# A change to a kernel

A Trainium2 kernel in raw Bass. Each change is traced through the code before it is run; then its result is given, and at the end why.

## The inputs

From the reference program:

~~~python
D_MODEL = 1024
BATCH = 1
SEQ = 256
DEPTH = 1
MEM_LEN = 256
HEAD_DIM = 64
MIX_WIDTH = D_MODEL
DA_WIDTH = MIX_WIDTH // 2
SB_WIDTH = MIX_WIDTH - DA_WIDTH
DA_HEADS = DA_WIDTH // (2 * HEAD_DIM)
DA_V = 2 * HEAD_DIM
SB_HEADS = SB_WIDTH // HEAD_DIM
DA_Q_COLS = DA_HEADS * 2 * HEAD_DIM
DA_K_COLS = DA_HEADS * 2 * HEAD_DIM
DA_V_COLS = DA_HEADS * DA_V
SB_COLS = SB_HEADS * HEAD_DIM
IN_COLS = DA_Q_COLS + DA_K_COLS + DA_V_COLS + 3 * SB_COLS
ROT_DIM = HEAD_DIM // 4
ROPE_THETA = 500000.0
X_HEADS = 4
X_HEAD_DIM = D_MODEL // X_HEADS
D_FF = 4 * D_MODEL
Q_BLOCK = 128
EPS = 1e-6
ROPE_THETA_2 = 10000.0
NORM_EPS = 1e-6
NEG = -1e30
NSA_HEADS = 12
NSA_KV_GROUPS = 3
NSA_HPG = NSA_HEADS // NSA_KV_GROUPS
CMP_BLOCK = 32
CMP_STRIDE = 16
CMP_HIDDEN = 256
SLC_BLOCK = 64
SLC_TOPK = 16
WIN_SIZE = 512
SLC_Q_BLOCK = 64
WIN_Q_BLOCK = 128
DIL_PAIRS = ((128, 1), (512, 4), (2048, 16))
DIL_GROUPS = len(DIL_PAIRS)
DIL_HPG = 4
DIL_HEADS = DIL_GROUPS * DIL_HPG
def setup_inputs(seed=0):
    out = dict(first_inputs(seed))
    for name, value in second_inputs(seed + 1).items():
        if name != "x":
            out[name + "_2"] = value
    return out
def setup_inputs(seed=0):
    import zlib
    import numpy as np
    out = dict(_drawn_inputs(seed))
    spreads = {}
    factors = {'lambda_k1': 3.127,
     'lambda_q2': 3.306,
     'g_subln': 4.834,
     'g_cross': 8.0,
     'g_mem': 8.0,
     'g_mlp': 3.211,
     'norm1_g_2': 7.557,
     'q_norm_a_2': 8.0,
     'k_norm_cmp_2': 8.0,
     'k_norm_slc_2': 8.0,
     'k_norm_win_2': 8.0,
     'cmp_k_pos_2': 5.913,
     'q_norm_b_2': 8.0,
     'k_norm_b_2': 8.0,
     'norm2_g_2': 8.825,
     'cmp_v_pos_2': 6.064}
    for name, (base, spread) in spreads.items():
        noise = np.random.default_rng([zlib.crc32(name.encode()), seed]).standard_normal(out[name].shape)
        drawn = base * np.exp(spread * noise) if base else spread * noise
        out[name] = __import__('jax').numpy.asarray(drawn.astype(out[name].dtype))
    for name, factor in factors.items():
        out[name] = (out[name] * factor).astype(out[name].dtype)
    return out
~~~

## The kernel

This version passes the check below. Parts that the changes do not touch are left out, as marked.

~~~python
import math
from contextlib import ExitStack
import numpy as np
import concourse.bass as bass
from concourse import mybir
D = 1024
S = 256
P = 128
NT = S // P
KT = D // P
HD = 64
EPS = 1e-6
# ... lines 13 to 24 left out
C_INV = 636
# ... lines 26 to 29 left out
def constants():
# ... lines 31 to 36 left out
    inv = np.power(f(10000.0), -np.arange(32, dtype=f) / f(32)).astype(f)
    for t in range(NT):
        ang = (np.arange(t * P, t * P + P, dtype=f)[:, None] * inv[None, :]).astype(f)
# ... lines 40 to 45 left out
    ang = ((16 * np.arange(CMP_N) + 31).astype(f)[:, None] * inv[None, :]).astype(f)
# ... lines 47 to 58 left out
def build(nc, a, out):
# ... lines 60 to 62 left out
    with ctx:
# ... lines 64 to 81 left out
        PS = ctx.enter_context(nc.psum_tensor("ps", [P, 4096], f32))
# ... lines 83 to 87 left out
        def bank(b, n=1):
            return PS[:, 512 * b:512 * (b + n)]
# ... lines 90 to 133 left out
        coef = small(4)
# ... lines 135 to 213 left out
        pv_done = sem("pv_done")
        post_done = sem("post_done")
# ... lines 216 to 362 left out
        units = []
        for t, hs in [(0, (0, 1)), (0, (2, 3)), (1, (0,)), (1, (1,)), (1, (2,)), (1, (3,))]:
            w = P * (t + 1)
            segs = []
            for c in range(2):
                for hh in hs:
# ... lines 369 to 372 left out
            units.append(dict(kind="diff", t=t, hs=hs, w=w, segs=segs, pr=pr1, mask=(w - P, maskb(C_CAUS, P))))
        U_X = len(units)
        for hh in range(4):
            qk = [[(qxT[:, 256 * k + P * t:256 * k + P * t + P], kmT[:, 256 * k:256 * k + 256])
                   for k in (2 * hh, 2 * hh + 1)] for t in range(NT)]
            units.append(dict(kind="cross", hs=(hh,), w=256, segs=[dict(qk=x) for x in qk], pr=pr1))
        U_A = len(units)
        for t in range(NT):
            w = P * (t + 1)
            n = 4 if t == 0 else 2
            for u in range(12 // n):
                hs = tuple(range(n * u, n * u + n, 2)) + tuple(range(n * u + 1, n * u + n, 2))
                segs = []
                for hh in hs:
                    r = slice(64 * (hh % 2), 64 * (hh % 2) + 64)
                    g = hh // 4
                    segs.append(dict(
                        row=r.start, qk=[(qbT[r, 256 * (hh // 2) + P * t:256 * (hh // 2) + P * t + P],
                             kbT[r, 256 * (hh // 2):256 * (hh // 2) + w])],
                        v=[u2[:, k, VB + 64 * hh:VB + 64 * hh + 64] for k in range(t + 1)], vw=64))
                units.append(dict(kind="dil", t=t, hs=hs, w=w, segs=segs, pr=pr2,
                                  mask=(0, maskb(C_DIL + 384 * (hs[0] // 4) + P * t, w))))
        U_N = len(units)
        for t in range(NT):
            w = P * (t + 1)
            for u, branches in [(u, (0, 1)) for u in range(6)] if t == 0 else [(u, (b,)) for u in range(6) for b in range(2)]:
                hs = (2 * u, 2 * u + 1)
                segs = []
                for hh in hs:
                    r = slice(64 * (hh % 2), 64 * (hh % 2) + 64)
                    g = hh // 4
                    for b in branches:
                        vcol, kc = (VS, VW)[b], 768 * b + 256 * g
                        segs.append(dict(
                            row=r.start, qk=[(qT[r, 256 * (hh // 2) + P * t:256 * (hh // 2) + P * t + P], kT[r, kc:kc + w])],
                            v=[u2[:, k, vcol + 64 * g:vcol + 64 * g + 64] for k in range(t + 1)], vw=64))
                units.append(dict(kind="nsa", t=t, hs=hs, w=w, segs=segs, pr=pr2, branches=branches,
                                  mask=(w - P, maskb(C_CAUS, P))))
        NU = len(units)
        for u in units:
            if u["kind"] in ("diff", "nsa"):
                u["own_mask"] = mbf[:, 3 * P - u["w"]:3 * P]
            if u["kind"] == "dil":
                u["own_mask"] = u["mask"][1]
            if u["kind"] == "cross":
                u["own_mask"] = None
            u["pv"] = u["segs"][:len(u["hs"])] if u["kind"] == "diff" else u["segs"]
            u["blocks"] = len(u["pv"]) * u["w"] // P
        dil_den, dil_nm = small(24), small(24)
        def den_of(n):
            u = units[n]
            if u["kind"] == "dil":
                b, k = 12 * u["t"] + u["hs"][0], len(u["segs"])
                return [x[:, b:b + k].rearrange("p (s r) -> p r s", r=2) for x in (dil_den, dil_nm)]
            k = len(u["segs"])
            return [x[:, 4 * n:4 * n + k].rearrange("p (r s) -> p r s", r=2) for x in (den, nmx)]
        gate_cols = [QB, QB + 512, QB + 1024, QA]
        def z_bank(j):
            return bank(4 + 2 * (j % 2), 2).rearrange("p (h x) -> p h x", h=2)[:, :, 0:384]
        def sb_cols(x, half):
            return x[0][:, 1024 + 512 * half:1536 + 512 * half]
        def ya_cols(x, t):
            return x[0][:, 0:1024].rearrange("p (k u) -> p k u", u=S)[:, :, P * t:P * t + P]
        ya_tile = bank(3).rearrange("p (k u) -> p k u", u=P)
        def cross_scores(n):
            return bank(4 + n % 2).rearrange("p (t x) -> p t x", t=NT)
        def cross_out(x, n):
            return x[0][:, 512 * (n - U_X):512 * (n - U_X) + 512]
# ... lines 441 to 446 stand in the diff
        def scores_of(n):
            if n >= U_A:
                m = group_of[n]
                b, c = 4 - 4 * (m % 2), 256 * GROUPS[m].index(n)
            else:
                b, c = 4 - 2 * (n % 2), 0
            half = bank(b, 2).rearrange("p (r x) -> p r x", r=2)[:, :, c:c + 256]
            return half.rearrange("p r (s w) -> p r s w", w=units[n]["w"])
        FILLS = [(1, 10), (1, 14), (1, MLP1 + 14),
                 (0, MLP1 + 16), (1, IN2 + 13), (0, IN2 + 15)]
        def fill_view(n, z):
            buf = FILLS[n][0]
            if n in (1, 5):
                return XB[buf].rearrange("p (k z u) -> p k z u", z=2, u=S)[:, :, z, :]
            return (XH, XL)[z][buf].rearrange("p (k u) -> p k u", u=S)
        def up_rows(x):
            return x.rearrange("p (c u) -> p c u", u=S)
        GAINS = {0: g_cross, 1: g_mlp, 2: g_one, 5: g_two}
        def fill_src(n):
            return h if n in GAINS else xn
        def raw_wait(eng, n):
            eng.wait_ge(raw_loaded[n % 3], 16 * (n // 3 + 1))
        TABLES_AT = {IN2: (0, 1), IN2 + 5: (2,), IN2 + 7: (3, 4)}
        block = ctx.enter_context(nc.Block())
        @block.sync
        def _(sp):
            sp.dma_start(packed, a["gT"]).then_inc(gT_loaded, 16)
            sp.dma_start(xT[:, 0:1024], a["xT"][:, 0:1024]).then_inc(xT_loaded[0], 16)
            misc = []
            for n, name in enumerate(("lambda_q1", "lambda_q2", "lambda_k1", "lambda_k2")):
                misc.append((lamv[:, 64 * n:64 * n + 64], a[name][0].partition_broadcast(P)))
            misc.append((gsub, a["g_subln"][0].rearrange("(p o) -> p o", o=1)))
            for n, name in enumerate(("q_norm_a_2", "k_norm_slc_2", "k_norm_win_2", "q_norm_b_2",
                                      "k_norm_b_2", "k_norm_cmp_2")):
                misc.append((gq[:, 64 * n:64 * n + 64], a[name][0].partition_broadcast(P)))
            for n, name in enumerate(("cmp_k_pos_2", "cmp_v_pos_2")):
                misc.append((vecs[16 * n:16 * n + 16, :], a[name][0].rearrange("(t q) d -> t (q d)", q=2)))
            for n, name in enumerate(("cmp_k_w2_2", "cmp_v_w2_2")):
                misc.append((w2sb[:, n, :, :], a[name][0].rearrange("(k p) n -> p k n", p=P)))
            lambdas, misc = misc[0:4], misc[4:]
            for n, (src, size, s) in enumerate(halves):
                if n in W1_AT:
                    sp.wait_ge(norm_used, 4)
                    sp.wait_ge(tb_done, 16)
                    for dst, kv, k0, nk in W1_PARTS[2 * W1_AT.index(n):2 * W1_AT.index(n) + 2]:
                        src1 = a[kv][0].rearrange("(k p) n -> p k n", p=P)[:, k0:k0 + nk, :]
                        sp.dma_start(dst, src1).then_inc(w1_loaded, 16)
                if n == 36:
                    sp.dma_start(gbuf[0][:, :], a["g_final"].partition_broadcast(P)).then_inc(gain_loaded, 16)
                if n >= 3:
                    if n in (3, 4):
                        sp.wait_ge(lo_first, 2 * (n - 2))
                    elif n - 3 == RAW_W1:
                        sp.wait_ge(raw_used, 1)
                    else:
                        sp.wait_ge(lo_done, los(n - 3))
                    if n in (5, 7, 8):
                        sp.wait_ge(lo_first, {5: 5, 7: 6, 8: 7}[n])
                dst = RAW[n % 3][:, 0:size].rearrange("p (k n) -> p k n", k=src.shape[1])
                if n < 3:
                    sp.dma_start(dst[:, 0:2, :], src[:, 0:2, :]).then_inc(raw_part[n], 16)
                    dst, src = dst[:, 2:4, :], src[:, 2:4, :]
                sp.dma_start(dst, src).then_inc(raw_loaded[n % 3], 16)
                if n == 0:
                    sp.dma_start(xT[:, 1024:2048], a["xT"][:, 1024:2048]).then_inc(xT_loaded[1], 16)
                if n == 3:
                    sp.dma_start(h[:, :, :], a["x"].rearrange("o (t p) d -> p (o t) d", p=P)).then_inc(x_loaded, 16)
# ... lines 514 to 588 left out
        def _(act):
            chain = [0]
            def link(ins):
                chain[0] += 1
                ins.then_inc(act_step, 1)
                act.wait_ge(act_step, chain[0])
# ... lines 595 to 643 left out
            def exps(n):
                u = units[n]
                dn, nm = den_of(n)
                act.wait_ge(mx_done, (GROUPS[group_of[n]][-1] if n >= U_A else n) + 1)
# ... lines 648 to 651 left out
                for i in range(last + 1):
                    c = slice(u["w"] * i, u["w"] * i + u["w"])
                    dst = u["pr"][n % 2][:, c]
                    if u["kind"] == "diff" and i // per == 1:
# ... lines 656 to 900 left out
            for n in range(U_A, NU):
                exps(n)
                if n - U_A in (1, 2):
                    hi(IN2 + 12, n - U_A - 1)
                if n - U_A in (14, 15):
                    hi(IN2 + 13, n - U_A - 14)
                if n - U_A == 23:
# ... lines 908 to 926 left out
        def _(dve):
# ... lines 928 to 931 left out
            def link(ins):
                chain[0] += 1
                ins.then_inc(dve_step, 1)
                dve.wait_ge(dve_step, chain[0])
# ... lines 936 to 1110 left out
                sn = bc(sc[:, 0].unsqueeze(2), [P, NT, 8, 8])
                cs = bc(sc[:, 1].unsqueeze(2), [P, NT, 8, 8])
                link(V.tensor_tensor(tmp[0], x1, cs, ALU.mult))
                link(V.tensor_tensor(tmp[1], x2, sn, ALU.mult))
                link(V.tensor_tensor(tmp[2], x2, cs, ALU.mult))
                link(V.tensor_tensor(tmp[3], x1, sn, ALU.mult))
                link(V.tensor_tensor(x1, tmp[0], tmp[1], ALU.subtract))
                V.tensor_tensor(x2, tmp[2], tmp[3], ALU.add).then_inc(qk_ready, 1)
            dve.wait_ge(rope_sin, 1)
            rope1(u_qa)
            evac(2, u_va, rows=rstd_n[:, 0:2])
            dve.wait_ge(cst_loaded, 16)
            rstd_diagonal(0)
            dve.wait_ge(qk_ready, 1)
            rope1(u_ka)
            dve.wait_ge(lam_loaded, 4 * 16)
            link(V.tensor_tensor(lamp, lamv[:, 0:128], lamv[:, 128:256], ALU.mult))
            V.tensor_reduce(lams, lamp.rearrange("p (a c) -> p a c", a=2), AX.X, ALU.add).then_inc(lam_arg, 1)
            take_rstd(bank(6))
            evac(3, qsT, 0.125, rb=True)
            for x, dst, scale in ((0, qaT, 0.125), (1, kaT, 1.0)):
                for b in range(2):
                    tb_take(lambda src: V.tensor_scalar(dst[:, 512 * b:512 * b + 512], src, scale, None, ALU.mult))
            dve.wait_ge(msk_loaded, 16)
            V.memset(mbf[:, P:2 * P], 0.0)
            V.tensor_copy(mbf[:, 2 * P:], msk).then_inc(masks_ready, 1)
            V.tensor_copy(identb, ident).then_inc(masks_ready, 1)
            dve.wait_ge(memT_loaded, 16)
            split_x(1, memT, 0, 4)
            evac(4, ksT, 1.0, rb=True)
            row_scale(1)
            split_x(1, memT, 4, 8)
            broadcast_rstd(1, bank(7), rBm)
            evac(5, u_vs, rows=rstd_n[:, 0:2])
            def maxima(n, u):
                sc, nm, per = scores_of(n), den_of(n)[1], len(u["segs"]) // 2
                if u["own_mask"] is None:
                    V.tensor_reduce(nm, sc, AX.X, ALU.max, negate=True).then_inc(mx_done, 1)
                    return
                for r in range(2):
                    for k in range(per):
                        x = V.tensor_tensor_reduce(sc[:, r, k, :], sc[:, r, k, :], u["own_mask"], -1.0, 3.0e38,
                                                   ALU.add, ALU.min, nm[:, r, k:k + 1])
                x.then_inc(mx_done, 1)
            def unit_loop(n0, n1, post, hook, early=lambda i: None, before=lambda n, u: None):
                for i in range(n0, n1 + 2):
                    if i < n1:
                        u = units[i]
                        dve.wait_ge(sc_done, i + 1)
                        maxima(i, u)
                    if n0 <= i - 1 < n1:
                        u = units[i - 1]
                        if u["kind"] == "diff":
                            combine(i - 1, u)
                        early(i)
                        dve.wait_ge(tr_done, i)
                        if i - 1 >= 2:
                            dve.wait_ge(pv_done, i - 2)
                        c = slice(0, P * u["blocks"])
                        V.tensor_copy(u["pr"][2 + (i - 1) % 2][:, c], bank(6)[:, c]).then_inc(pt_done, 1)
                    if i - 2 >= n0:
                        before(i - 2, units[i - 2])
                        dve.wait_ge(pv_done, i - 1)
                        post(i - 2, units[i - 2])
                    hook(i)
            def group_loop(post, hook, early, before):
                for i in range(U_A, NU + 3):
# ... lines 1178 to 1185 stand in the diff
                        u = units[n]
                        dve.wait_ge(tr_done, n + 1)
# ... lines 1188 to 1193 stand in the diff
                        post(i - 3, units[i - 3])
                    hook(i)
            def combine(n, u):
                dve.wait_ge(ex_done, n + 1)
                nh, w = len(u["hs"]), u["w"]
                dn = den_of(n)[0]
                p = u["pr"][n % 2]
                link(V.reciprocal(coef[:, 0:nh], dn[:, 1]))
                for s in range(nh):
                    V.tensor_scalar(coef[:, 2 + s:3 + s], coef[:, s:s + 1], nlam, dn[:, 0, s:s + 1],
                                    ALU.mult, ALU.mult).then_inc(dve_step, 1)
                chain[0] += nh
                dve.wait_ge(dve_step, chain[0])
                for s in range(nh):
                    p0, p1 = p[:, w * s:w * s + w], scores_of(n)[:, 1, s, :]
                    x = V.scalar_tensor_tensor(p0, p1, coef[:, 2 + s:3 + s], p0, ALU.mult, ALU.add)
                x.then_inc(diff_done, 1)
                dve.wait_ge(diff_done, n + 1)
            def post_diff(n, u):
                nh = len(u["hs"])
                dn = den_of(n)[0]
                link(V.reciprocal(dn[:, 1], dn[:, 0]))
                y = xn[:, u["t"], P * u["hs"][0]:P * u["hs"][0] + P * nh].rearrange("p (h d) -> p h d", d=P)
                V.tensor_tensor(y, bank(7)[:, 0:P * nh].rearrange("p (h d) -> p h d", d=P),
                                bc(dn[:, 1].unsqueeze(2), [P, nh, P]), ALU.mult).then_inc(ya_part, 1)
                dve.wait_ge(ya_part, n + 1)
                for s in range(nh):
                    c = 512 * u["t"] + P * (u["hs"][0] + s)
                    x = V.scalar_tensor_tensor(sq1[:, c:c + P], bank(7)[:, P * s:P * s + P], dn[:, 1, s:s + 1],
                                               y[:, s], ALU.mult, ALU.mult)
                x.then_inc(post_done, 1)
                dve.wait_ge(post_done, n + 1)
            def early_diff(i):
                if i == 2:
                    V.tensor_copy(tri2, cst[:, C_TRI:C_TRI + 256]).then_inc(tri_ready, 1)
                    evac(6, kmT[:, 0:1024], 1.0, rb=True, rB=rBm)
            def hook_diff(i):
                if i == 7:
                    evac(7, kmT[:, 1024:2048], 1.0, rb=True, rB=rBm)
            dve.wait_ge(misc_loaded, 11 * 16)
            link(V.tensor_scalar(gsub, gsub, 1.0 - LAM_INIT, None, ALU.mult))
            dve.wait_ge(lam_exp, 1)
            link(V.tensor_tensor(nlam, lame[:, 1:2], lame[:, 0:1], ALU.subtract))
            link(V.tensor_scalar(nlam, nlam, -LAM_INIT, None, ALU.add))
            unit_loop(0, U_X, post_diff, hook_diff, early_diff)
            ya = xn[:, :, 0:512]
            V.tensor_reduce(ss_s, sq1.rearrange("p (s c) -> p s c", c=P), AX.X, ALU.add).then_inc(sub_sq, 1)
            def sub_norm():
                dve.wait_ge(sub_y0, 1)
                newton(rs_s, ss_s, y0_s, P)
                yv = ya.rearrange("p t (h c) -> p t h c", c=P)
                rv = rs_s.rearrange("p (t h) -> p t h", t=NT)
                V.tensor_tensor(yv, yv, bc(rv.unsqueeze(3), [P, NT, 4, P]), ALU.mult).then_inc(ya_ready, 1)
            def ya_to_lo(t):
                dve.wait_ge(ya_hi, t + 1)
                V.scalar_tensor_tensor(ya_cols(XL, t), ya_tile, gsub, ya_cols(XH, t).bitcast(f32),
                                       ALU.mult, ALU.subtract).then_inc(ya_lo, 1)
            def sb_to_lo(half):
                dve.wait_ge(sb_hi, half + 1)
                V.tensor_tensor(sb_cols(XL, half), bank(2), sb_cols(XH, half).bitcast(f32),
                                ALU.subtract).then_inc(sb_lo, 1)
            for half in range(2):
                if half == 1:
                    sb_to_lo(0)
                    ya_to_lo(0)
                for j in (2 * half, 2 * half + 1):
                    dve.wait_ge(z_ln, j + 1)
# ... lines 1261 to 1282 left out
            def cross_den(n):
                dve.wait_ge(ex_done, n + 1)
                V.reciprocal(den[:, 4 * n:4 * n + 2], den[:, 4 * n:4 * n + 2]).then_inc(xden_done, 1)
# ... lines 1286 to 1289 left out
            def cross_lo(n):
                dve.wait_ge(xo_hi, n - U_X + 1)
                V.tensor_tensor(cross_out(XL, n), bank(7), cross_out(XH, n).bitcast(f32),
                                ALU.subtract).then_inc(post_done, 1)
# ... lines 1294 to 1503 left out
                V.tensor_copy(vg[32 * i:32 * i + 15, :, i, :], vsrc[32 * i:32 * i + 15])
            dve.wait_ge(kc_sq, 1)
            V.tensor_reduce(ss_h[0:15, 0:3], ksq.rearrange("p (g c) -> p g c", g=3), AX.X, ALU.add).then_inc(kc_ss, 1)
            V.tensor_tensor(ka, k3, bc(kcT1.unsqueeze(1), [15, 3, 64]), ALU.mult)
            for z in range(2):
                V.tensor_tensor(kv[:, :, 32 * z:32 * z + 32], k3[:, :, 32 - 32 * z:64 - 32 * z],
                                bc(kcT2[:, 32 * z:32 * z + 32].unsqueeze(1), [15, 3, 32]), ALU.mult)
            V.tensor_copy(vg[0:15, :, 0, :], vsrc[0:15]).then_inc(tb_evac, 1)
            tb[0] += 1
            dve.wait_ge(tb_evac, tb[0])
            link(V.tensor_tensor(kva, kva, kvb, ALU.add))
            dve.wait_ge(kc_y0, 1)
            newton(rs_h[0:15, 0:3], ss_h[0:15, 0:3], y0_h[0:15, 0:3], HD)
            for d in range(2):
                last = V.tensor_tensor(kd[:, :, d], ka, bc(rs_h[0:15, 0:3].unsqueeze(2), [15, 3, HD]), ALU.mult)
            last.then_inc(kc_ready, 1)
            dve.wait_ge(kc_ready, 2)
            for b in range(3):
                tb_take(lambda src: V.tensor_copy(kT[:, 512 * b:512 * b + 512], src))
            dve.wait_ge(tb_done, tb[0] + 1)
            src = bank(tb_at(tb[0]))[:, 0:48].rearrange("p (g c) -> p g c", g=3)[:, :, 0:15]
            kb = kcB.rearrange("p (g z c) -> p g z c", g=3, z=2)
            link(V.tensor_copy(kb[0:64, :, 0, 0:15], src[0:64]))
            V.tensor_copy(kb[64:128, :, 1, 0:15], src[64:128]).then_inc(tb_evac, 1)
            tb[0] += 1
            dve.wait_ge(tb_evac, tb[0])
            signal(kc_ready, 1)
            x = u2[:, :, QB:QB + 768].rearrange("p t (m c) -> p t m c", c=HD)
            head_norm(3, QB, 12, [x])
            s4 = scb[:, :].rearrange("p (t m c) -> p t m c", t=NT, m=12)
            s3 = scb[:, :].rearrange("p (s c) -> p s c", c=CMP_N)
            cma = cst[:, C_CMA:C_CMA + 30].rearrange("p (t c) -> p t c", t=NT)
            cmm = cst[:, C_CMM:C_CMM + 30].rearrange("p (t c) -> p t c", t=NT)
            tb_take(lambda src: V.tensor_tensor(
                s4, src[:, 0:384].rearrange("p (t m c) -> p t m c", t=NT, m=12)[:, :, :, 0:15],
                bc(cma.unsqueeze(2), [P, NT, 12, CMP_N]), ALU.add))
            link(V.tensor_reduce(smax, s3, AX.X, ALU.max))
            V.tensor_tensor(s3, s3, bc(smax.unsqueeze(2), [P, 24, CMP_N]), ALU.subtract).then_inc(cs_arg, 1)
            link(V.memset(pc, 0.0))
            dve.wait_ge(sg_sig, 1)
            dve.wait_ge(cs_exp, 1)
            link(V.tensor_reduce(cden, s3, AX.X, ALU.add))
            link(V.reciprocal(cden, cden))
            g4 = sgn.rearrange("p (t m b) -> p t m b", t=NT, b=3)
            c3 = cden.rearrange("p (t m) -> p t m", t=NT)
            link(V.tensor_tensor(c3, c3, g4[:, :, :, 0], ALU.mult))
            link(V.tensor_tensor(s4, s4, bc(cmm.unsqueeze(2), [P, NT, 12, CMP_N]), ALU.mult))
            V.tensor_tensor(pc.rearrange("p (s c) -> p s c", c=32)[:, :, 0:15], s3,
                            bc(cden.unsqueeze(2), [P, 24, CMP_N]), ALU.mult).then_inc(pc_ready, 1)
            for b in range(3):
                tb_take(lambda src: V.tensor_scalar(qbT[:, 512 * b:512 * b + 512], src, 0.125, None, ALU.mult))
            tb_take(lambda src: V.tensor_copy(pcT[0], src))
            tb_take(lambda src: V.tensor_copy(pcT[1], src[:, 0:256]))
            signal(pc_ready, 1)
            dve.wait_ge(evac_act, 1)
            head_norm(4, KB, 12, [u2[:, :, KB:KB + 768].rearrange("p t (m c) -> p t m c", c=HD)])
            for b in range(3):
                t, c = divmod(512 * b, 768)
                if c + 512 <= 768:
                    tb_take(lambda src: V.tensor_copy(xn[:, t, c:c + 512], src))
                else:
                    dve.wait_ge(tb_done, tb[0] + 1)
                    src = bank(tb_at(tb[0]))
                    link(V.tensor_copy(xn[:, t, c:768], src[:, 0:768 - c]))
                    V.tensor_copy(xn[:, t + 1, 0:c + 512 - 768], src[:, 768 - c:512]).then_inc(tb_evac, 1)
                    tb[0] += 1
                    dve.wait_ge(tb_evac, tb[0])
# ... lines 1571 to 1577 stand in the diff
                for m in range(2):
                    c = coef[:, m:m + 1]
                    V.tensor_scalar(c, c, g4[:, u["t"], h0 + m, g:g + 1], None, ALU.mult).then_inc(dve_step, 1)
                chain[0] += 2
                dve.wait_ge(dve_step, chain[0])
            def post_single(n, u):
                if n == NU - 2:
                    fill_lo_block(0)
                for m in range(2):
                    c = 64 * (u["hs"][0] + m)
                    y = xn[:, u["t"], c:c + 64]
                    last = V.scalar_tensor_tensor(y, values_of(n)[:, 64 * m:64 * m + 64], coef[:, m:m + 1], y,
                                                  ALU.mult, ALU.add)
                last.then_inc(post_done, 1)
# ... lines 1592 to 1601 stand in the diff
                y = xn[:, t, 64 * h0:64 * h0 + 128].rearrange("p (m c) -> p m c", c=64)
                link(V.tensor_tensor(y, y, vm2[:, :, 0], ALU.add))
                V.tensor_tensor(y, y, vm2[:, :, 1], ALU.add).then_inc(post_done, 1)
                dve.wait_ge(post_done, n + 1)
            def post_nsa(n, u):
                (post_single if len(u["branches"]) == 1 else post_double)(n, u)
            def post_dil(n, u):
                k = len(u["segs"])
                c = 512 + 64 * u["hs"][0]
                V.tensor_copy(u2[:, u["t"], c:c + 64 * k].rearrange("p (s r c) -> p r s c", r=2, c=64),
                              bank(7)[:, 0:64 * k].rearrange("p (r s c) -> p r s c", r=2, c=64)).then_inc(post_done, 1)
            def gate_evac(g):
                s = IN2 + 9 + g
                dve.wait_ge(strip_done, s + 1)
                src = bank(strips[s]["pair"], 2).rearrange("p (t c) -> p t c", t=NT)
                V.tensor_tensor(u2[:, :, gate_cols[g]:gate_cols[g] + 512], src,
                                bc(r45.unsqueeze(2), [P, NT, 512]), ALU.mult).then_inc(evac_done, 1)
                dve.wait_ge(evac_done, strips[s]["evac"])
                signal(gates_in, 1)
            by_group = "p (t g i) -> p t g i"
            dlv = [x.rearrange(by_group, t=NT, g=3) for x in (dl[0], dl[1])]
            d8v = [x.rearrange("p (t i) -> p t i", t=NT) for x in d8]
            def dilation_max():
                dve.wait_ge(post_done, U_N)
                link(V.tensor_reduce(d8v[0], dil_nm.rearrange(by_group, t=NT, g=3).rearrange("p t g i -> p t i g"),
                                     AX.X, ALU.min))
                V.tensor_tensor(dlv[1], bc(d8v[0].unsqueeze(2), [P, NT, 3, 4]),
                                dil_nm.rearrange(by_group, t=NT, g=3), ALU.subtract).then_inc(dl_arg, 1)
            def dilation_weights():
                dve.wait_ge(dl_exp, 1)
                link(V.tensor_tensor(dl[0], dl[1], dil_den, ALU.mult))
                link(V.tensor_reduce(d8v[1], dlv[0].rearrange("p t g i -> p t i g"), AX.X, ALU.add))
                link(V.reciprocal(d8[2], d8[1]))
                link(V.tensor_tensor(dlv[1], dlv[1], bc(d8v[2].unsqueeze(2), [P, NT, 3, 4]), ALU.mult))
            def hook2(i):
                if i == U_N + 2:
                    dilation_max()
                if i == U_N + 5:
                    dilation_weights()
                    signal(dl_weights, 1)
                if i == U_N + 16:
                    signal(xn_ready, 2)
                if i == NU + 1:
                    dve.wait_ge(dl_mixed, 2)
                    signal(xn_ready, 1)
                    fill_lo_block(1)
            def early2(i):
                if i - U_A == 12:
                    gate_evac(2)
            gate_evac(0)
            group_loop(lambda n, u: (post_nsa if u["kind"] == "nsa" else post_dil)(n, u), hook2, early2, coefs_nsa)
            signal(xn_ready, 1)
            fill_lo_block(2)
            fill_lo_block(3)
            dve.wait_ge(gates_sig, 2)
            for b in range(4):
                t, n = b % 2, b // 2
                bank_wait(3, b)
                c = slice(512 * n, 512 * n + 512)
                link(V.tensor_tensor(bank(b), bank(b), u2[:, t, gate_cols[n]:gate_cols[n] + 512], ALU.mult))
                gb = u2[:, t, gate_cols[2 + n]:gate_cols[2 + n] + 512]
                link(V.tensor_tensor(gb, bank(yb_bank(b)), gb, ALU.mult))
                V.tensor_tensor(xn[:, t, c], bank(b), gb, ALU.add).then_inc(xn_ready, 1)
                if b >= 1:
                    fill_lo_block(b - 1)
            signal(evac_done, 1)
            fill_lo_block(3)
# ... lines 1669 to 1674 left out
        def _(pe):
# ... lines 1676 to 1791 left out
            def fill(k, posts={}):
                for b in range(4):
                    if b in posts:
                        pe.wait_ge(post_done, posts[b])
# ... lines 1796 to 1822 left out
            def unit_loop(n0, n1, hook):
                for i in range(n0, n1 + 2):
                    if i < n1:
                        u = units[i]
# ... lines 1827 to 1842 left out
                                                    skip_group_check=True)
                        last.then_inc(sc_done, 1)
                    hook(i)
                    if n0 <= i - 1 < n1:
                        if units[i - 1]["kind"] == "diff":
                            pe.wait_ge(diff_done, i)
                        else:
                            pe.wait_ge(ex_done, i)
                        if i - 1 >= 1:
                            pe.wait_ge(pt_done, i - 1)
                        for q in range(units[i - 1]["blocks"]):
                            last = T.transpose(bank(6)[:, P * q:P * q + P],
                                               units[i - 1]["pr"][(i - 1) % 2][:, P * q:P * q + P], ident)
                        last.then_inc(tr_done, 1)
                    if i - 2 >= n0:
                        n = i - 2
                        u = units[n]
                        pe.wait_ge(pt_done, n + 1)
                        if n >= 1 and n < NU - 1:
                            pe.wait_ge(post_done, n)
                        pt = u["pr"][2 + n % 2]
                        nk = u["w"] // P
                        for si, sg in enumerate(u["pv"]):
                            for k in range(nk):
                                c = u["w"] * si + P * k
                                last = T.matmul(values_of(n)[:, sg["vw"] * si:sg["vw"] * si + sg["vw"]],
                                                pt[:, c:c + P], sg["v"][k], start=k == 0, stop=k == nk - 1)
                        last.then_inc(pv_done, 1)
            def group_scores(m):
                ns = GROUPS[m]
                if m >= 2:
                    pe.wait_ge(ex_done, GROUPS[m - 2][-1] + 1)
                begun = [False, False]
                for n in ns:
                    u, sc = units[n], scores_of(n)
                    if u["own_mask"] is not None:
                        continue
                    c, mk = u["mask"]
                    for r in range(2):
                        T.matmul(sc[:, r, :, c:c + mk.shape[1]], identb,
                                 mk.unsqueeze(1).broadcast_to([P, len(u["segs"]) // 2, mk.shape[1]]),
                                 start=not begun[r], stop=False, skip_group_check=True)
                        begun[r] = True
                for n in ns:
                    u, sc = units[n], scores_of(n)
                    per = len(u["segs"]) // 2
                    for k in range(per):
                        for r in range(2):
                            q, kk = u["segs"][per * r + k]["qk"][0]
                            last = T.matmul(sc[:, r, k, :], q, kk, start=not begun[r], stop=True, skip_group_check=True)
                            begun[r] = True
                last.then_inc(sc_done, len(ns))
            def group_loop(hook):
                for i in range(U_A, NU + 3):
                    if i < NU and GROUPS[group_of[i]][0] == i:
                        group_scores(group_of[i])
                    hook(i)
                    if U_A <= i - 2 < NU:
                        n = i - 2
                        u = units[n]
                        pe.wait_ge(ex_done, n + 1)
                        pe.wait_ge(pt_done, n)
                        for q in range(u["blocks"]):
                            last = T.transpose(bank(6)[:, P * q:P * q + P], u["pr"][n % 2][:, P * q:P * q + P], ident)
                        last.then_inc(tr_done, 1)
                    if i - 3 >= U_A:
                        n = i - 3
# ... lines 1910 to 1916 stand in the diff
                            for k in range(nk):
                                c = u["w"] * si + P * k
                                last = T.matmul(values_of(n)[:, 64 * si:64 * si + 64], pt[:, c:c + P], sg["v"][k],
                                                start=k == 0, stop=k == nk - 1)
                        last.then_inc(pv_done, 1)
            def mlp_products(s0, s1):
                filled_strip(s0)
                strip(s0 + 1)
                strip(s0 + 2)
                with pe.Fori(0, MLP_TURNS) as i:
                    for s in range(s0 + 3, s0 + 7):
                        strip(s, i=i)
                ups[0] += 2 * (MLP_TURNS - 1)
                a_n[0] += 2 * (MLP_TURNS - 1)
                if s1 == NS:
                    strip(s1 - 1)
                    return
                pe.wait_ge(a_lo, 8)
                last_strip(s1 - 1)
            def first_strip():
                d, hi_, lo_, xh, xl = strips[0], HI[0], LO[0], XH[0], XL[0]
                xs = {"h": xh, "l": xl}
                ws = {"h": hi_, "l": lo_}
                order = [("hh", 0), ("lh", 0), ("hh", 2), ("lh", 2), ("hl", 0), ("hl", 2),
                         ("hh", 4), ("lh", 4), ("hh", 6), ("lh", 6), ("hl", 4), ("hl", 6)]
                for (x, w), k0 in order:
                    if w == "h" and k0 == 0:
                        pe.wait_ge(hi_first, 1)
                    elif w == "h":
                        pe.wait_ge(hi_done, k0 // 2)
                    else:
                        pe.wait_ge(lo_first, 1 + k0 // 2)
                    pe.wait_ge(split_hi if x == "h" else split_lo, k0 + 2)
                    for k in (k0, k0 + 1):
                        for o in range(NT):
                            last = T.matmul(bank(d["pair"] + o), xs[x][:, S * k + P * o:S * k + P * o + P],
                                            ws[w][:, 512 * k:512 * k + 512], start=x + w == "hh" and k == 0,
                                            stop=x + w == "hl" and k == 7, skip_group_check=True)
                last.then_inc(strip_done, 1)
            pe.wait_ge(idle_ready, 1)
            keep_busy(7, 44)
            first_strip()
            strip(1)
            strip(2)
            strip(3, 0, 16)
            pe.wait_ge(cst_loaded, 16)
            broadcast_rstd(bank(6))
            strip(3, 16)
            pe.wait_ge(rb_taken, 1)
            pe.wait_ge(qk_ready, 2)
            for u in (u_qa, u_ka):
                head_T(lambda pair, t: u[:, t, P * pair:P * pair + P], 4)
            strip(4)
            strip(5)
            pe.wait_ge(masks_ready, 2)
            pe.wait_ge(tb_evac, tb[0])
            broadcast_rstd(bank(7))
            pe.wait_ge(evac_done, strips[2]["evac"])
            pe.wait_ge(split_lo, 2 * KT)
            def hook1(i):
                if i < 3:
                    strip(6, 11 * i, min(32, 11 * i + 11))
                else:
                    strip(7, 32 * (i - 3) // 5, 32 * (i - 2) // 5)
                if i == 0:
                    pe.wait_ge(rb_taken, 2)
# ... lines 1983 to 2028 left out
            for half in range(2):
                z_scores(2 * half)
                if half == 0:
                    pe.wait_ge(post_done, U_X)
# ... lines 2033 to 2059 left out
            def cross_products(n):
                pe.wait_ge(ex_done, n - 1)
                for t, sg in enumerate(units[n]["segs"]):
# ... lines 2063 to 2073 left out
            def cross_values(n):
                pe.wait_ge(pt_done, n + 1)
                pe.wait_ge(post_done, n)
# ... lines 2077 to 2098 left out
            pe.wait_ge(post_done, U_X + 2)
# ... lines 2100 to 2107 left out
            pe.wait_ge(post_done, U_A)
# ... lines 2109 to 2201 left out
            def hook2(i):
                k = i - U_A
# ... lines 2204 to 2211 left out
                if k == 27:
                    assert tb[0] == TB_Y2, tb[0]
                    pe.wait_ge(ex_done, NU - 1)
# ... lines 2215 to 2223 left out
            pe.wait_ge(post_done, NU)
# ... lines 2225 to 2254 left out
def kernel(**inputs):
# ... lines 2256 to 2261 left out
    for name in _INS:
        v = _np.ascontiguousarray(inputs[name])
        arrays[f"in_{name}"] = v
        aps[name] = nc.dram_tensor(f"in_{name}", v.shape, _mybir.dt.from_np(v.dtype), kind="ExternalInput").ap()
    for name in ("x", "mem"):
        v = _np.asarray(inputs[name])[0].T.reshape(KT, P, S).transpose(1, 0, 2).reshape(P, KT * S)
        arrays[f"in_{name}T"] = _np.ascontiguousarray(v)
        aps[f"{name}T"] = nc.dram_tensor(f"in_{name}T", v.shape, _mybir.dt.float32, kind="ExternalInput").ap()
    v = _np.concatenate([_np.asarray(inputs[name]).reshape(KT, P).T for name in ("g_mix", "g_mem")], axis=1)
    inv = _np.broadcast_to(constants()[:, C_INV:C_INV + 8], (P, 8))
    pos = _np.ascontiguousarray(_np.asarray(inputs["positions"])[0].reshape(NT, P).T).view(_np.float32)
    v = _np.concatenate([v, inv, pos], axis=1)
    arrays["in_gT"] = _np.ascontiguousarray(v)
    aps["gT"] = nc.dram_tensor("in_gT", v.shape, _mybir.dt.float32, kind="ExternalInput").ap()
# ... lines 2276 to 2278 left out
    aps["gx"] = nc.dram_tensor("in_gx", v.shape, _mybir.dt.float32, kind="ExternalInput").ap()
    arrays["in_cst"] = constants()
    aps["cst"] = nc.dram_tensor("in_cst", arrays["in_cst"].shape, _mybir.dt.float32, kind="ExternalInput").ap()
    out = nc.dram_tensor("out", (1, S, D), _mybir.dt.float32, kind="ExternalOutput").ap()
# ... lines 2283 to 2285 left out
~~~

## The check

Each version is built for the chip and then run in the instruction-level simulator with its race detector on. The run must end, and the outputs must be finite and agree with the reference within bounds. A version can fail by a data race, a semaphore race, a deadlock, NaN or inf, wrong values, a read of memory that it has not written, or a refusal by the build. The simulator fills memory that was never written with NaN and refuses most reads of bytes that still belong to an earlier tile. The race detector takes semaphore waits and drains, with what follows from them, as order. Queue order serves between TensorE's matmuls and transposes, except in the row-tile case below; on another engine it does not order a compute instruction's write after an earlier compute instruction's read, whatever the distance. It also counts as data races, when nothing orders them, two engines on one PSUM bank and 32-partition quadrant, reads included; two matmuls from different row tiles of one tiling mode into one bank and quadrant; and two Pool instructions in which different Q7 cores both read or both write the same 16 partitions, the cores being counted from each operand's start partition. A wait on an engine's compute instruction covers its earlier compute instructions. Most reads of SBUF or PSUM bytes last written under another tensor's name are refused, padding included.

## Change 1, to the kernel above

~~~diff
--- before.py
+++ after.py
@@ -441,6 +441,8 @@
         def wide(x):
             return x.rearrange("p (h x) -> p h x", h=2)
         def values_of(n):
+            if U_A <= n < NU - 1:
+                return bank(7)[:, 256 * (n % 2):256 * (n % 2) + 256]
             return bank(4 if n == NU - 1 else 7)
         GROUPS = [(U_A,)] + [(n, n + 1) for n in range(U_A + 1, NU - 2, 2)] + [(NU - 2,), (NU - 1,)]
         group_of = {n: m for m, ns in enumerate(GROUPS) for n in ns}
@@ -1178,8 +1180,7 @@
                     if i < NU and GROUPS[group_of[i]][0] == i:
                         ns = GROUPS[group_of[i]]
                         dve.wait_ge(sc_done, ns[-1] + 1)
-                        for n in ns:
-                            maxima(n, units[n])
+                        maxima(i, units[i])
                     early(i)
                     if U_A <= i - 2 < NU:
                         n = i - 2
@@ -1188,6 +1189,8 @@
                         dve.wait_ge(pv_done, n - 1)
                         c = slice(0, P * u["blocks"])
                         V.tensor_copy(u["pr"][2 + n % 2][:, c], bank(6)[:, c]).then_inc(pt_done, 1)
+                    if i < NU and GROUPS[group_of[i]] == (i, i + 1):
+                        maxima(i + 1, units[i + 1])
                     if i - 3 >= U_A:
                         before(i - 3, units[i - 3])
                         dve.wait_ge(pv_done, i - 2)
@@ -1571,7 +1574,12 @@
             for b in range(3):
                 tb_take(lambda src: V.tensor_copy(kbT[:, 512 * b:512 * b + 512], src))
             def coefs_nsa(n, u):
-                if u["kind"] != "nsa" or len(u["branches"]) == 2:
+                if u["kind"] != "nsa":
+                    return
+                if len(u["branches"]) == 2:
+                    link(V.reciprocal(coef.rearrange("p (r s) -> p r s", r=2), den_of(n)[0]))
+                    cv = coef.rearrange("p (m b) -> p m b", b=2)
+                    link(V.tensor_tensor(cv, cv, g4[:, u["t"], u["hs"][0]:u["hs"][0] + 2, 1:3], ALU.mult))
                     return
                 h0, g = u["hs"][0], 1 + u["branches"][0]
                 link(V.reciprocal(coef[:, 0:2].rearrange("p (r s) -> p r s", r=2), den_of(n)[0]))
@@ -1592,10 +1600,7 @@
                 dve.wait_ge(post_done, n + 1)
             def post_double(n, u):
                 t, h0 = u["t"], u["hs"][0]
-                v, inv = values_of(n)[:, 0:256], values_of(n)[:, 256:260]
-                link(V.reciprocal(inv.rearrange("p (r s) -> p r s", r=2), den_of(n)[0]))
-                link(V.tensor_tensor(coef.rearrange("p (m b) -> p m b", b=2), inv.rearrange("p (m b) -> p m b", b=2),
-                                     g4[:, t, h0:h0 + 2, 1:3], ALU.mult))
+                v = values_of(n)
                 v4 = v.rearrange("p (s c) -> p s c", c=64)
                 link(V.tensor_tensor(v4, v4, bc(coef.unsqueeze(2), [P, 4, 64]), ALU.mult))
                 vm2 = v.rearrange("p (m b c) -> p m b c", b=2, c=64)
@@ -1910,7 +1915,7 @@
                         u = units[n]
                         pe.wait_ge(pt_done, n + 1)
                         if n < NU - 1:
-                            pe.wait_ge(post_done, n)
+                            pe.wait_ge(post_done, max(n - 1, U_A))
                         pt = u["pr"][2 + n % 2]
                         nk = u["w"] // P
                         for si, sg in enumerate(u["pv"]):
~~~

### Trace

1. The hunks in order.
 - `values_of`: for `U_A <= n < NU - 1` the PV result of unit n moves from the start of bank 7 to 256 columns of it. Even n takes 0:256, odd n takes 256:512.
 - DVE `group_loop`: `maxima(i, ...)` stays early, and the second unit's maxima moves behind the `pt_done` copy.
 - `coefs_nsa`: it gains the two-branch case and writes all 4 columns of `coef`.
 - `post_double`: it loses its scratch columns 256:260 and the coefficient arithmetic.
 - PE `group_loop`: the PV wait goes from `post_done >= n` to `post_done >= max(n - 1, U_A)`.

2. Widths. Do the halves hold every unit? A dil unit at t=0 has n=4 segments of 64, which is 256 columns. At t=1 it has 2 segments, 128 columns. An nsa unit at t=0 has 2 heads by 2 branches, 256 columns; at t=1 it has 128. Each matmul writes `values_of(n)[:, 64 * si:64 * si + 64]`, so at most 256. `post_dil` was not changed and still reads `bank(7)[:, 0:64 * k]`, not `values_of(n)`. For odd dil units this reads within columns 0:256 while PV(n) wrote within 256:512. This is a real addressing fault: an odd dil unit copies the half belonging to the even unit before it. For U_A: 6 diff + 4 cross = 10, so U_A = 10. Dil has 3 units at t=0 and 6 at t=1, so U_N = 19. Units 11, 13, 15 and 17 would carry the wrong values.

3. Moved maxima. Could the later maxima starve ACT or PE? Take the group (11, 12). DVE at i=11 waits `sc_done` 13, runs maxima(11), and has no copy, since i-2 = 9 is below U_A. It then runs maxima(12). `exps(11)` waits `mx_done` 13 and gets it there. For the group (13, 14), at i=13 the copy for n=11 waits `tr_done` 12. The PE issues that transpose in its own trip i=13 after `ex_done` 12, which needs `mx_done` 13, met at i=11. No cycle arises. The order of `mx_done` increments stays 13, 14, 15. The single-unit groups (10), (NU-2) and (NU-1) fail the pair test and run maxima once.

4. `coefs_nsa`. Is `den` ready when it is read before the `pv_done` wait? For unit n it runs in DVE trip n+3. In trip n+2 the DVE already waited `tr_done` n+1, and the PE's transpose of n waited `ex_done` n+1. So ACT's sums are ordered ahead. `coef` has 4 columns (`small(4)`), both steps go through `link`, and the previous nsa post ends with `dve.wait_ge(post_done, n + 1)`, so no read of `coef` is overtaken. `g4[..., 1:3]` has shape [P, 2, 2], matching `cv`.

5. The loosened PV wait, run by hand. DVE trip i does the copy of unit i-2 and then, later in the same trip, post of unit i-3. For unit 11 the copy is in trip 13 and brings `pt_done` to 12. `post(10)` comes after it in trip 13. The PE's PV(11) waits `pt_done` 12 and `post_done` max(10, 10) = 10. Ten is the value left after the cross units, which the PE already waited for with `pe.wait_ge(post_done, U_A)`. So nothing in these two waits holds PV(11) until `post(10)` has finished. The old line asked for 11, which covered exactly that.

6. Does any other edge order them? In PE trip i=14, before PV(11), the transposes of unit 12 wait `ex_done` 13 and `pt_done` 12. `exps(12)` waits `mx_done` 13, signalled in DVE trip 11. `group_scores` at trip 13 waits only `ex_done` of two groups back. None reaches past the copy of trip 13. In the other direction, `post(10)` waits `pv_done` 11, which covers PV(10) and not PV(11). Lines inside PE `hook2` and `exps` are partly left out, so the middle trip is also checked: PV(20) needs `pt_done` 21 and `post_done` 19, while `post(19)`, which makes 20, sits behind that copy. The same gap appears on nearly every trip up to PV(NU-2).

7. What the two touch. PV(11) writes bank 7, columns 256:512, on all 128 partitions. `post_dil(10)` reads bank 7, columns 0:256, on the same partitions. The bytes are disjoint, but the Trainium skill's PSUM page states that a TensorE write and a VectorE access in one bank and 32-partition quadrant collide even at disjoint columns, and that guarding must be by bank and quadrant. The check counts such pairs as a race. In the nsa part `post_double` both reads and writes bank 7 while the next PV writes it.

8. Accumulation bits. Would `start` in one half spoil the other? Each segment's group runs start to stop in sequence on the PE, and finished data in the other half is kept when only bits are cleared. That closes on the `start=k == 0, stop=k == nk - 1` line. The last unit, NU-1, keeps bank 4 and its old absence of a wait.

9. Ranking. The bank 7 conflict begins with PV(11) against `post(10)`. The unchanged `post_dil` address also gives a fault: for unit 11 its read of columns 0:256 is unordered with PV(12)'s write of those same columns, since PV(12) needs `post_done` 11 only. Both lead first to the race detector, while wrong values would be seen only when the outputs are compared. The forecast is a data race on PSUM bank 7 between TensorE and VectorE.

Verdict before the run: it fails with a data race (chance of passing: 3 in 100).

### Result

The version failed with a data race.

~~~text
PsumBankConflict: PSUM bank conflict (core 0): PE WRITE(ps) and the earlier DVE READ(ps) both use PSUM bank 7, partitions 0-31, and nothing orders them: the earlier instruction is DVE instruction #496 and engine PE is only synchronized with DVE instructions through #491.
Prior Instruction I-2947 : DVE TensorCopy wait:S[pv_done]>=11 out=[dt.float32@arena_set+512:[[16712, 128], [64, 2], [128, 2], [1, 64]]] in=[dt.float32@ps_set+3584:[[4096, 128], [1, 256]]]  update:S[post_done]++1
Current Instruction I-6290 :  PE Matmult wait:S[post_done]>=10 out=[dt.float32@ps_set+3840:[[4096, 128], [1, 64]]] in=[dt.float32@arena_set+3748:[[16712, 128], [1, 64]], dt.float32@arena_set+16200:[[16712, 128], [1, 128]]] start_tensor_calc=True stop_tensor_calc=True tile_size=(128, 128) tile_position=(0, 0) 
~~~

## Trying a fix

Steps 5 to 7 and 9 found this fault: the Matmult at ps_set+3840, waiting `S[post_done]>=10`, is PV(11), and DVE #496, reading from ps_set+3584, is `post_dil(10)`; PE knows DVE only through #491. A repair that keeps the halves in bank 7 must order `post(n-1)` before PV(n) there and give `post_dil` its half, as step 2 requires.

~~~diff
--- before.py
+++ after.py
@@ -1615,5 +1615,5 @@
                 c = 512 + 64 * u["hs"][0]
                 V.tensor_copy(u2[:, u["t"], c:c + 64 * k].rearrange("p (s r c) -> p r s c", r=2, c=64),
-                              bank(7)[:, 0:64 * k].rearrange("p (r s c) -> p r s c", r=2, c=64)).then_inc(post_done, 1)
+                              values_of(n)[:, 0:64 * k].rearrange("p (r s c) -> p r s c", r=2, c=64)).then_inc(post_done, 1)
             def gate_evac(g):
                 s = IN2 + 9 + g
@@ -1916,5 +1916,5 @@
                         pe.wait_ge(pt_done, n + 1)
                         if n < NU - 1:
-                            pe.wait_ge(post_done, max(n - 1, U_A))
+                            pe.wait_ge(post_done, n)
                         pt = u["pr"][2 + n % 2]
                         nk = u["w"] // P
~~~

PV(11) now waits `post_done` 11, so the bank is quiet when either half is written, and odd dil units read columns 256:512. `post(10)` needs only PV(10), so the printed waits form no cycle. The early coefficients and moved maxima stay. The remaining risk is a left-out wait in `hook2` or `exps` that meets the later second maxima; since printed hooks look loosely coupled, a pass is likely. Chance of passing: 88 in 100.

The patched version passed the check.

The run confirms that the patched version passes the check; it was not run on a chip. The restored wait cures the fault and gives up the overlap of PV(n) with `post(n-1)`. The `post_dil` hunk was not tested alone. The forecast's "odd dil units read columns 256:512" holds for unit 11; units 13, 15 and 17 read 256:384. Its risk in `hook2` and `exps` was a guess at left-out lines.

## Why change 1 failed

The deciding rule, from the Trainium skill's PSUM page, goes by bank and 32-partition quadrant, so the parity halves of `values_of` protect nothing against a write and a read in one bank. Before the change, `pe.wait_ge(post_done, n)` gave that order.

For the second fault, which no run showed, a reader must take the address that the writer used.

A chip would be harmed whenever the two overlap: the PSUM page records status 1004 and wrong data for a TensorE write against a VectorE read in one bank and quadrant, even at disjoint columns.

The trace in hindsight. Step 5 decided it, and step 7 supplied the bank rule; both hold.

Step 6 rested partly on left-out lines of `hook2` and `exps`; the message settles the doubt for PV(11). The same gap on later trips was not shown by a run.

The second fault, `post_dil` reading `bank(7)[:, 0:64 * k]` for odd units 11, 13, 15 and 17, stands in the code of the failing version, but no run showed its wrong values. In the patched version `post_dil` reads through `values_of(n)`.

To carry over. When a change splits one PSUM bank into column halves and loosens the wait between a TensorE write and a ScalarE or VectorE access, check order per bank and 32-partition quadrant, not per byte. Check also that every reader takes its address from the changed helper.
